# Re-phasing of the normalisation block pipeline (scale, split high, split low, residual write-back) across the vector, scalar and GPSIMD streams

A Trainium2 kernel in raw Bass, reviewed for correctness before it was run.

## The reference

~~~python
import math
import jax, jax.numpy as jnp
from jax import lax
import numpy as np
D_MODEL = 2048
BATCH = 1
SEQ = 256
DEPTH = 1
N_Q_HEADS = 32
N_KV_HEADS = 4
GROUP = N_Q_HEADS // N_KV_HEADS
HEAD_DIM = 64
ATTN_WIDTH = N_Q_HEADS * HEAD_DIM
KV_WIDTH = N_KV_HEADS * HEAD_DIM
WINDOW = 128
BLOCK = 128
NEG_INF = -1e30
N_BUCKETS = 32
MAX_DISTANCE = 128
LRU_WIDTH = D_MODEL
LRU_BLOCKS = 16
LRU_BLOCK_W = LRU_WIDTH // LRU_BLOCKS
CONV_WIDTH = 4
LRU_C = 8.0
D_FF = 4 * D_MODEL
EPS = 1e-6
IN_SPLITS = (LRU_WIDTH, LRU_WIDTH, ATTN_WIDTH, KV_WIDTH, KV_WIDTH, D_MODEL, D_MODEL)
IN_WIDTH = sum(IN_SPLITS)
def _rms_norm(x, g):
    xf = x.astype(jnp.float32)
    y = xf * lax.rsqrt(jnp.mean(xf * xf, axis=-1, keepdims=True) + EPS)
    return (y * g.astype(jnp.float32)).astype(x.dtype)
def _modulate(h, shift, scale):
    return h * (1.0 + scale[:, None, :]) + shift[:, None, :]
def _causal_depthwise_conv(x, w, b):
    s = x.shape[1]
    xp = jnp.pad(x, ((0, 0), (CONV_WIDTH - 1, 0), (0, 0)))
    y = b
    for k in range(CONV_WIDTH):
        y = y + xp[:, k:k + s] * w[k]
    return y
def _rg_lru(x, wa, ba, wx, bx, lam):
    b_, s, w = x.shape
    xb = x.reshape(b_, s, LRU_BLOCKS, LRU_BLOCK_W)
    r = jax.nn.sigmoid(jnp.einsum("bshi,hij->bshj", xb, wa).reshape(b_, s, w) + ba)
    i = jax.nn.sigmoid(jnp.einsum("bshi,hij->bshj", xb, wx).reshape(b_, s, w) + bx)
    log_a = -LRU_C * r.astype(jnp.float32) * jax.nn.softplus(-lam.astype(jnp.float32))
    a = jnp.exp(log_a)
    mult = jnp.sqrt(-jnp.expm1(2.0 * log_a))
    mult = jnp.where(jnp.arange(s)[None, :, None] == 0, 1.0, mult)
    u = mult * (i * x).astype(jnp.float32)
    def step(h, au):
        a_t, u_t = au
        h = a_t * h + u_t
        return h, h
    h0 = jnp.zeros((b_, w), jnp.float32)
    _, hs = lax.scan(step, h0, (jnp.swapaxes(a, 0, 1), jnp.swapaxes(u, 0, 1)))
    return jnp.swapaxes(hs, 0, 1).astype(x.dtype)
def _t5_causal_bucket(rel):
    max_exact = N_BUCKETS // 2
    relf = jnp.maximum(rel, 1).astype(jnp.float32)
    large = max_exact + (jnp.log(relf / max_exact) / math.log(MAX_DISTANCE / max_exact)
                         * (N_BUCKETS - max_exact)).astype(jnp.int32)
    large = jnp.minimum(large, N_BUCKETS - 1)
    return jnp.where(rel < max_exact, rel, large)
def _band_bias_and_mask(rel_bias, n_blocks):
    qi = jnp.arange(BLOCK)[:, None]
    ki = jnp.arange(2 * BLOCK)[None, :]
    rel = qi + BLOCK - ki
    bucket = _t5_causal_bucket(jnp.maximum(rel, 0))
    bias = jnp.transpose(rel_bias[bucket], (2, 0, 1)).astype(jnp.float32)
    bias = bias.reshape(N_KV_HEADS, GROUP, BLOCK, 2 * BLOCK)
    kpos = jnp.arange(n_blocks)[:, None, None] * BLOCK - BLOCK + ki[None]
    valid = (kpos >= 0) & (rel[None] >= 0) & (rel[None] < WINDOW)
    return bias, valid
def _swa_sink_attention(q, k, v, sinks, rel_bias):
    b_, s, _ = q.shape
    n = s // BLOCK
    bias, valid = _band_bias_and_mask(rel_bias, n)
    q = q.reshape(b_, n, BLOCK, N_KV_HEADS, GROUP, HEAD_DIM)
    def band(t):
        t = t.reshape(b_, s, N_KV_HEADS, HEAD_DIM)
        tp = jnp.pad(t, ((0, 0), (BLOCK, 0), (0, 0), (0, 0)))
        tp = tp.reshape(b_, n + 1, BLOCK, N_KV_HEADS, HEAD_DIM)
        return jnp.concatenate([tp[:, :-1], tp[:, 1:]], axis=2)
    kb, vb = band(k), band(v)
    logits = jnp.einsum("bnqkgd,bnskd->bnkgqs", q, kb,
                        preferred_element_type=jnp.float32) * (HEAD_DIM ** -0.5)
    logits = jnp.where(valid[None, :, None, None], logits + bias[None, None], NEG_INF)
    sink = sinks.astype(jnp.float32).reshape(N_KV_HEADS, GROUP)[None, None, :, :, None, None]
    m = jnp.maximum(jnp.max(logits, axis=-1, keepdims=True), sink)
    e = jnp.exp(logits - m)
    p = e / (jnp.sum(e, axis=-1, keepdims=True) + jnp.exp(sink - m))
    o = jnp.einsum("bnkgqs,bnskd->bnqkgd", p.astype(vb.dtype), vb)
    return o.reshape(b_, s, ATTN_WIDTH)
def first_inputs(seed: int = 0) -> dict:
    key = jax.random.key(seed)
    ks = jax.random.split(key, 24)
    f32 = jnp.float32
    L, D = DEPTH, D_MODEL
    def nrm(k, shape, scale):
        return jax.random.normal(k, shape, f32) * scale
    a_c = jax.random.uniform(ks[12], (L, LRU_WIDTH), f32, 0.9, 0.999)
    a0 = a_c ** (1.0 / LRU_C)
    lam = jnp.log(a0) - jnp.log1p(-a0)
    return {
        "x": nrm(ks[0], (BATCH, SEQ, D), 1.0),
        "c": nrm(ks[1], (BATCH, D), 1.0),
        "w_ada": nrm(ks[2], (L, D, 6 * D), 0.5 * D ** -0.5),
        "b_ada": nrm(ks[3], (L, 6 * D), 0.02),
        "norm1_g": 1.0 + nrm(ks[4], (L, D), 0.02),
        "w_in": nrm(ks[5], (L, D, IN_WIDTH), D ** -0.5),
        "conv_w": nrm(ks[6], (L, CONV_WIDTH, LRU_WIDTH), CONV_WIDTH ** -0.5),
        "conv_b": nrm(ks[7], (L, LRU_WIDTH), 0.02),
        "lru_wa": nrm(ks[8], (L, LRU_BLOCKS, LRU_BLOCK_W, LRU_BLOCK_W), LRU_BLOCK_W ** -0.5),
        "lru_ba": nrm(ks[9], (L, LRU_WIDTH), 0.02),
        "lru_wx": nrm(ks[10], (L, LRU_BLOCKS, LRU_BLOCK_W, LRU_BLOCK_W), LRU_BLOCK_W ** -0.5),
        "lru_bx": nrm(ks[11], (L, LRU_WIDTH), 0.02),
        "lru_lambda": lam,
        "w_lru_out": nrm(ks[13], (L, LRU_WIDTH, D), LRU_WIDTH ** -0.5),
        "w_attn_out": nrm(ks[14], (L, ATTN_WIDTH, D), ATTN_WIDTH ** -0.5),
        "attn_sinks": nrm(ks[15], (L, N_Q_HEADS), 1.0),
        "rel_bias": nrm(ks[16], (N_BUCKETS, N_Q_HEADS), 0.5),
        "w_out": nrm(ks[17], (L, D, D), D ** -0.5),
        "norm2_g": 1.0 + nrm(ks[18], (L, D), 0.02),
        "w_ff1": nrm(ks[19], (L, D, D_FF), D ** -0.5),
        "w_ff2": nrm(ks[20], (L, D_FF, D), D_FF ** -0.5),
        "final_g": 1.0 + nrm(ks[21], (D,), 0.02),
    }
def first_block(x, c, w_ada, b_ada, norm1_g, w_in, conv_w, conv_b, lru_wa, lru_ba, lru_wx,
              lru_bx, lru_lambda, w_lru_out, w_attn_out, attn_sinks, rel_bias, w_out,
              norm2_g, w_ff1, w_ff2, final_g):
    split_idx = list(np.cumsum(IN_SPLITS)[:-1])
    c_act = jax.nn.silu(c)
    for l in range(DEPTH):
        mod = jnp.dot(c_act, w_ada[l]) + b_ada[l]
        shift1, scale1, gate1, shift2, scale2, gate2 = jnp.split(mod, 6, axis=-1)
        h = _modulate(_rms_norm(x, norm1_g[l]), shift1, scale1)
        proj = jnp.einsum("bsd,de->bse", h, w_in[l])
        lru_x, lru_gate, q, k, v, g_a, g_b = jnp.split(proj, split_idx, axis=-1)
        xc = _causal_depthwise_conv(lru_x, conv_w[l], conv_b[l])
        rec = _rg_lru(xc, lru_wa[l], lru_ba[l], lru_wx[l], lru_bx[l], lru_lambda[l])
        y_a = jnp.einsum("bsw,wd->bsd", rec * jax.nn.gelu(lru_gate, approximate=True),
                         w_lru_out[l])
        att = _swa_sink_attention(q, k, v, attn_sinks[l], rel_bias)
        y_b = jnp.einsum("bsw,wd->bsd", att, w_attn_out[l])
        merged = jax.nn.sigmoid(g_a) * y_a + jax.nn.sigmoid(g_b) * y_b
        x = x + gate1[:, None, :] * jnp.einsum("bsd,de->bse", merged, w_out[l])
        h2 = _modulate(_rms_norm(x, norm2_g[l]), shift2, scale2)
        ff = jnp.square(jax.nn.relu(jnp.einsum("bsd,df->bsf", h2, w_ff1[l])))
        x = x + gate2[:, None, :] * jnp.einsum("bsf,fd->bsd", ff, w_ff2[l])
    return _rms_norm(x, final_g)
DEPTH_2 = 2
HEAD_DIM_2 = 128
H_FOX = 6
H_DSA = 6
H_MEM = 4
D_FOX = H_FOX * HEAD_DIM_2
D_DSA = H_DSA * HEAD_DIM_2
D_MEMG = H_MEM * HEAD_DIM_2
D_MIX = D_FOX + D_DSA + D_MEMG
IDX_HEADS = 16
IDX_DIM = 64
INDEX_TOPK = 256
N_MEM = 256
Q_BLOCK = 128
ROPE_THETA = 10000.0
LN_EPS = 1e-5
ALPHA = (2 * DEPTH_2) ** 0.25
BETA = (8 * DEPTH_2) ** -0.25
NEG = -1e30
SPLITS = (
    D_FOX, D_FOX, D_FOX, D_FOX, H_FOX,
    D_DSA, D_DSA, D_DSA, D_DSA,
    IDX_HEADS * IDX_DIM, IDX_DIM, IDX_HEADS,
    D_MEMG, D_MEMG,
)
N_IN = sum(SPLITS)
def rope(x, pos):
    d = x.shape[-1]
    half = d // 2
    inv_freq = ROPE_THETA ** (-jnp.arange(half, dtype=jnp.float32) / half)
    ang = pos.astype(jnp.float32)[:, None] * inv_freq[None, :]
    cos = jnp.cos(ang)[None, :, None, :].astype(x.dtype)
    sin = jnp.sin(ang)[None, :, None, :].astype(x.dtype)
    x1, x2 = x[..., :half], x[..., half:]
    return jnp.concatenate([x1 * cos - x2 * sin, x2 * cos + x1 * sin], axis=-1)
def to_blocks(a):
    b, s = a.shape[0], a.shape[1]
    return jnp.moveaxis(a.reshape(b, s // Q_BLOCK, Q_BLOCK, *a.shape[2:]), 1, 0)
def from_blocks(a):
    a = jnp.moveaxis(a, 0, 1)
    return a.reshape(a.shape[0], a.shape[1] * a.shape[2], *a.shape[3:])
def fox_attention(q, k, v, cum_logf):
    b, s, h, d = q.shape
    scale = d ** -0.5
    key_pos = jnp.arange(s)
    c_keys = jnp.transpose(cum_logf, (0, 2, 1))
    q_pos = key_pos.reshape(s // Q_BLOCK, Q_BLOCK)
    def one_block(args):
        qb, cb, tb = args
        sc = jnp.einsum('bqhd,bkhd->bhqk', qb, k).astype(jnp.float32) * scale
        sc = sc + (jnp.transpose(cb, (0, 2, 1))[:, :, :, None] - c_keys[:, :, None, :])
        causal = tb[:, None] >= key_pos[None, :]
        sc = jnp.where(causal[None, None], sc, NEG)
        p = jax.nn.softmax(sc, axis=-1).astype(v.dtype)
        return jnp.einsum('bhqk,bkhd->bqhd', p, v)
    out = lax.map(one_block, (to_blocks(q), to_blocks(cum_logf), q_pos))
    return from_blocks(out)
def dsa_attention(q, k, v, q_idx, k_idx, w_idx):
    b, s, h, d = q.shape
    topk = min(INDEX_TOPK, s // 4)
    scale = d ** -0.5
    idx_scale = IDX_DIM ** -0.5
    key_pos = jnp.arange(s)
    q_pos = key_pos.reshape(s // Q_BLOCK, Q_BLOCK)
    def one_block(args):
        qb, qib, wb, tb = args
        rel = jax.nn.relu(jnp.einsum('bqhi,bki->bqhk', qib, k_idx).astype(jnp.float32) * idx_scale)
        score = jnp.einsum('bqhk,bqh->bqk', rel, wb.astype(jnp.float32))
        causal = tb[:, None] >= key_pos[None, :]
        score = jnp.where(causal[None], score, NEG)
        _, sel = lax.top_k(score, topk)
        valid = sel <= tb[None, :, None]
        kg = jax.vmap(lambda kk, ii: kk[ii])(k, sel)
        vg = jax.vmap(lambda vv, ii: vv[ii])(v, sel)
        sc = jnp.einsum('bqhd,bqkhd->bhqk', qb, kg).astype(jnp.float32) * scale
        sc = jnp.where(jnp.transpose(valid, (0, 1, 2))[:, None], sc, NEG)
        p = jax.nn.softmax(sc, axis=-1).astype(vg.dtype)
        return jnp.einsum('bhqk,bqkhd->bqhd', p, vg)
    out = lax.map(one_block, (to_blocks(q), to_blocks(q_idx), to_blocks(w_idx), q_pos))
    return from_blocks(out)
def memory_attention(q, k_mem, v_mem):
    scale = q.shape[-1] ** -0.5
    sc = jnp.einsum('bshd,bmhd->bhsm', q, k_mem).astype(jnp.float32) * scale
    p = jax.nn.softmax(sc, axis=-1).astype(v_mem.dtype)
    return jnp.einsum('bhsm,bmhd->bshd', p, v_mem)
def layer_norm(z, g, b):
    zf = z.astype(jnp.float32)
    mu = jnp.mean(zf, axis=-1, keepdims=True)
    var = jnp.mean(jnp.square(zf - mu), axis=-1, keepdims=True)
    out = (zf - mu) * lax.rsqrt(var + LN_EPS) * g.astype(jnp.float32) + b.astype(jnp.float32)
    return out.astype(z.dtype)
def hybrid_layer(x, mem, w_in, b_forget, w_mem_kv, w_out, ln_gain, ln_bias):
    b, s, _ = x.shape
    pos = jnp.arange(s)
    h = jnp.einsum('bsd,dn->bsn', x, w_in)
    offsets = np.cumsum(SPLITS)[:-1].tolist()
    (fq, fk, fv, fg, f_logit,
     dq, dk, dv, dg,
     iq, ik, iw,
     mq, mg) = jnp.split(h, offsets, axis=-1)
    heads = lambda t, nh: t.reshape(b, s, nh, HEAD_DIM_2)
    log_f = jax.nn.log_sigmoid(f_logit.astype(jnp.float32) + b_forget.astype(jnp.float32))
    cum_logf = jnp.cumsum(log_f, axis=1)
    y_fox = fox_attention(heads(fq, H_FOX), heads(fk, H_FOX), heads(fv, H_FOX), cum_logf)
    y_fox = y_fox.reshape(b, s, D_FOX) * jax.nn.silu(fg)
    q_idx = rope(iq.reshape(b, s, IDX_HEADS, IDX_DIM), pos)
    k_idx = rope(ik.reshape(b, s, 1, IDX_DIM), pos)[:, :, 0, :]
    w_idx = iw * (IDX_HEADS ** -0.5)
    y_dsa = dsa_attention(rope(heads(dq, H_DSA), pos), rope(heads(dk, H_DSA), pos), heads(dv, H_DSA),
                          q_idx, k_idx, w_idx)
    y_dsa = y_dsa.reshape(b, s, D_DSA) * jax.nn.silu(dg)
    kv = jnp.einsum('bmd,dn->bmn', mem, w_mem_kv)
    k_mem, v_mem = jnp.split(kv, 2, axis=-1)
    m = mem.shape[1]
    y_mem = memory_attention(heads(mq, H_MEM), k_mem.reshape(b, m, H_MEM, HEAD_DIM_2),
                             v_mem.reshape(b, m, H_MEM, HEAD_DIM_2))
    y_mem = y_mem.reshape(b, s, D_MEMG) * jax.nn.silu(mg)
    y = jnp.concatenate([y_fox, y_dsa, y_mem], axis=-1)
    y = jnp.einsum('bsn,nd->bsd', y, w_out)
    return layer_norm(ALPHA * x + y, ln_gain, ln_bias)
def second_inputs(seed: int = 0) -> dict:
    key = jax.random.key(seed)
    ks = jax.random.split(key, 8)
    x = jax.random.normal(ks[0], (BATCH, SEQ, D_MODEL), jnp.float32)
    mem = jax.random.normal(ks[1], (BATCH, N_MEM, D_MODEL), jnp.float32)
    w_in = jax.random.normal(ks[2], (DEPTH_2, D_MODEL, N_IN), jnp.float32) * D_MODEL ** -0.5
    b_forget = 3.0 + 0.5 * jax.random.normal(ks[3], (DEPTH_2, H_FOX), jnp.float32)
    w_mem_kv = jax.random.normal(ks[4], (DEPTH_2, D_MODEL, 2 * D_MEMG), jnp.float32) * D_MODEL ** -0.5
    w_out = jax.random.normal(ks[5], (DEPTH_2, D_MIX, D_MODEL), jnp.float32) * (D_MIX ** -0.5) * BETA
    ln_gain = 1.0 + 0.05 * jax.random.normal(ks[6], (DEPTH_2, D_MODEL), jnp.float32)
    ln_bias = 0.02 * jax.random.normal(ks[7], (DEPTH_2, D_MODEL), jnp.float32)
    return {"x": x, "mem": mem, "w_in": w_in, "b_forget": b_forget, "w_mem_kv": w_mem_kv,
            "w_out": w_out, "ln_gain": ln_gain, "ln_bias": ln_bias}
def second_block(x, mem, w_in, b_forget, w_mem_kv, w_out, ln_gain, ln_bias):
    h = x
    for l in range(DEPTH_2):
        h = hybrid_layer(h, mem, w_in[l], b_forget[l], w_mem_kv[l], w_out[l], ln_gain[l], ln_bias[l])
    return h
def setup_inputs(seed=0):
    out = dict(first_inputs(seed))
    for name, value in second_inputs(seed + 1).items():
        if name != "x":
            out[name + "_2"] = value
    return out
def reference(
    x, c, w_ada, b_ada, norm1_g, w_in, conv_w, conv_b, lru_wa, lru_ba, lru_wx, lru_bx,
    lru_lambda, w_lru_out, w_attn_out, attn_sinks, rel_bias, w_out, norm2_g, w_ff1, w_ff2,
    final_g, mem_2, w_in_2, b_forget_2, w_mem_kv_2, w_out_2, ln_gain_2, ln_bias_2,
):
    x = first_block(
        x, c, w_ada, b_ada, norm1_g, w_in, conv_w, conv_b, lru_wa, lru_ba, lru_wx, lru_bx,
        lru_lambda, w_lru_out, w_attn_out, attn_sinks, rel_bias, w_out, norm2_g, w_ff1, w_ff2,
        final_g,
    )
    return second_block(
        x, mem_2, w_in_2, b_forget_2, w_mem_kv_2, w_out_2, ln_gain_2, ln_bias_2,
    )
_drawn_inputs = setup_inputs
def setup_inputs(seed=0):
    import zlib
    import numpy as np
    out = dict(_drawn_inputs(seed))
    spreads = {}
    factors = {'norm1_g': 8.0,
     'conv_b': 5.41,
     'lru_wa': 2.68,
     'lru_ba': 8.0,
     'lru_bx': 8.0,
     'attn_sinks': 8.0,
     'rel_bias': 3.42,
     'norm2_g': 5.761,
     'final_g': 2.689,
     'mem_2': 3.666,
     'b_forget_2': 40.752,
     'w_mem_kv_2': 3.523}
    for name, (base, spread) in spreads.items():
        noise = np.random.default_rng([zlib.crc32(name.encode()), seed]).standard_normal(out[name].shape)
        drawn = base * np.exp(spread * noise) if base else spread * noise
        out[name] = __import__('jax').numpy.asarray(drawn.astype(out[name].dtype))
    for name, factor in factors.items():
        out[name] = (out[name] * factor).astype(out[name].dtype)
    return out
~~~

## The kernel before

This version passed the check below.

Parts that the change does not touch are left out, as marked.

~~~python
import math
from collections import namedtuple
from contextlib import ExitStack
from dataclasses import dataclass, field
import numpy as np
import concourse.bass as bass
from concourse import mybir
F32 = mybir.dt.float32
F32R = mybir.dt.float32r
ALU = mybir.AluOpType
ACT = mybir.ActivationFunctionType
AX = mybir.AxisListType
D = 2048
S = 256
NB = D // 128
EPS = 1e-6
LN_EPS = 1e-5
ALPHA = 4 ** 0.25
NEG = -1e30
TAKEN = -3e38
SC1 = 64 ** -0.5
SC2 = 128 ** -0.5
# ... lines 23 to 25 left out
V_LNG, V_LNB, V_C, V_ADA, V_SINK, V_BF = 176, 208, 240, 256, 352, 384
V_END = 396
C_ONE, C_ID, C_DUP, C_SWAP, C_U = 0, 128, 256, 384, 512
C_COS128, C_SIN128, C_COS64, C_SIN64, C_END = 768, 1024, 1280, 1536, 1792
CH = 1024
NRAW = 10
NSP = 4
AHEAD = NSP - 1
PERM = [(b, 8 + b) if b < 8 else (8 + b, 16 + b) for b in range(16)]
# ... lines 35 to 292 left out
def mirrored(ap):
    a = [list(z) for z in ap.ap]
    step, n = a[-1]
    return bass.AP(tensor=ap.tensor, offset=ap.offset + step * (n - 1), ap=a[:-1] + [[-step, n]])
def v32(ap):
    return ap.bitcast(F32)
def pair(t, j):
# ... lines 300 to 303 left out
def _build(nc, ctx, d_x, d_mem, d_vec, d_cst, d_hot, d_relb, d_ada, d_lru, d_w, d_s2, d_out):
# ... lines 305 to 315 left out
    RES = at("RES", [128, NB, S], place(NB * S * 4))
    o_h = place(2 * NB * S * 4)
    Hhi, Hlo = at("Hhi", [128, NB, S], o_h, F32R), at("Hlo", [128, NB, S], o_h + 16384, F32R)
    o_a = place(4 * 16384)
    o_acc = place(4096)
# ... lines 321 to 328 left out
    TG = at("TG", [128, 4, 512], place(4 * 2048))
# ... lines 330 to 336 left out
    LP = at("LP", [128, 3, 2, S], o_lp)
    PT = at("PT", [128, 2, 4, 128], o_pt)
    BT = at("BT", [128, 2, 2, S], o_bt)
    SM = at("SM", [128, 4, 6, 2], o_sm)
    MX8 = at("MX8", [128, 2, 8], o_sm + 192)
    CS, SPH = at("CS", [128, NB], o_sm + 256), at("SPH", [128, NB], o_sm + 320)
    LPS = at("LPS", [128, 8, 16], o_lp)
    LW = [at(f"LW{c}", [128, CH], o_lp + 4096 * c if c < 3 else o_kv + 4096) for c in range(4)]
    hot, relb, gsb = at("hot", [32, 384], o_kv), at("relb", [32, 32], o_kv + 1536), at("gsb", [32, 384], o_kv + 2048)
    sumS, sumT = (LP[:, i, :, :].rearrange("p a s -> p (a s)") for i in range(2))
    Rv, R2, R3, R4 = (BT[:, i // 2, i % 2, :] for i in range(4))
    Rq = LP[:, 2, 0, :]
    acc = [at("acc0", [128, CH], o_acc), at("acc1", [128, CH], o_a)]
    KM, VM = at("KM", [128, 4, S], o_kv), at("VM", [128, 2, 512], o_kv + 4096)
    KT, VT = at("KT", [128, 2, S], o_kv), at("VT", [128, 2, 256], o_kv + 2048)
    XR = at("XR", [128, NB, S], o_a + 32768)
    AT, XC, AA, MM = (at(n, [128, NB, S], o_a + 16384 * i) for i, n in enumerate(("AT", "XC", "AA", "MM")))
    Zh, Zl = at("Zh", [128, NB, S], o_a + 16384, F32R), at("Zl", [128, NB, S], o_a + 32768, F32R)
    TB = at("TB", [128, NB, S], o_a + 16384)
    Gh, Gl = at("Gh", [128, NB, S], o_a, F32R), at("Gl", [128, NB, S], o_a + 32768, F32R)
    MH = [at("Mh0", [128, NB, S], o_a + 16384, F32R), at("Mh1", [128, NB, S], o_a + 16384, F32R)]
    ML = [at("Ml0", [128, NB, S], o_a + 49152, F32R), at("Ml1", [128, NB, S], o_a + 32768, F32R)]
    Fh = [at(f"Fh{i}", [128, 8, S], o_a + 32768 * i, F32R) for i in range(2)]
    Fl = [at(f"Fl{i}", [128, 8, S], o_a + 32768 * i + 8192, F32R) for i in range(2)]
    DQ, DK, DV = at("DQ", [128, 6, S], o_a), at("DK", [128, 6, S], o_a + 6144), at("DV", [128, 2, 768], o_a + 12288)
    FQ, FK, FV = (at("FQ", [128, 6, S], o_a + 18432), at("FK", [128, 6, S], o_a + 24576),
                  at("FV", [128, 2, 768], o_a + 30720))
    MQ, IQ = at("MQ", [128, 4, S], o_a + 36864), at("IQ", [128, 8, S], o_a + 40960)
    Y = at("Y", [128, NB, S], o_a + 49152)
    Yh, Yl = at("Yh", [128, NB, S], o_a + 49152, F32R), at("Yl", [128, NB, S], o_a, F32R)
    IK, SC = at("IK", [128, S], o_acc), at("SC", [128, 384], o_acc + 1024)
    TK, LF = at("TK", [128, 2, 22], o_acc + 2560), at("LF", [128, 2, 6], o_acc + 2752)
    CQ, SMALL = at("CQ", [128, 2, 6], o_acc + 2816), at("SMALL", [128, 6, 16], o_acc + 2880)
    bank = [nc.alloc_psum_tensor(f"bank{i}", [128, 512], F32) for i in range(3)]
    pS2 = nc.alloc_psum_tensor("pS2", [128, 2, 512], F32)
    pS = pS2[:, 0, :]
    pT, pO, pM = (nc.alloc_psum_tensor(f"p{i}", [128, 512], F32) for i in "TOM")
    banks = [bank[0], bank[1], bank[2], pS, pS2[:, 1, :], pO, pT]
    gdram = nc.dram_tensor("gtab", (32, 384), F32, kind="Internal").ap()
    def v(c, n=1):
        return vec[:, c:c + n]
    def tslot(b):
        return TG[:, 2 + (b // 2) % 2, (b % 2) * 256:(b % 2) * 256 + 256]
    def sem(name):
        return ctx.enter_context(nc.semaphore(f"s_{name}"))
# ... lines 382 to 393 left out
    s_mup, s_mu, s_sh, s_zc, s_zs, s_totz, s_td, s_cen, s_cenp = (
        sem(n) for n in ("mup", "mu", "sh", "zc", "zs", "totz", "td", "cen", "cenp"))
    s_xr, s_sl, s_slp, s_hh, s_h, s_hp = (sem(n) for n in ("xr", "sl", "slp", "hh", "h", "hp"))
    s_a1 = sem("a1")
    s_sp, s_gt, s_gsb, s_gms, s_pre, s_lg, s_lt, s_ls, s_lm, s_lu, s_la, s_sr, s_scan = (
# ... lines 399 to 428 left out
    FOLD = {g: n for n, g in enumerate((2, 0, 3, 1, 4, 5, 6, 7, 8, 9, 10, 11))}
# ... lines 430 to 438 left out
    for i, first in enumerate((0, 16, 20, 36, 52)):
        tensors[f"H{i + 1}"] = (Hhi, Hlo)
        ready[f"H{i + 1}"] = lambda kt, i=i, first=first: (s_h, first + (kt // 4 if i == 1 else kt) + 1)
    for i in range(2):
        tensors[f"M{i}"] = (MH[i], ML[i])
# ... lines 444 to 459 left out
    def job_heads(job, l):
        nk = 256 if job.kind == "mem" else 128 * (job.t + 1)
        Q, K, V = {"mem": (MQ, KM, VM), "dsa": (DQ, DK, DV), "fox": (FQ, FK, FV)}[job.kind]
# ... lines 463 to 485 left out
    for l in range(2):
        for name, dst, half, n0, count in (("iq", IQ, 32, 0, 4), ("dq", DQ, 64, 4, 3), ("dk", DK, 64, 7, 3)):
            for j in range(count):
                turned += 16 * (128 // half)
                ropes[name, count * l + j] = (dst, j, half, 10 * l + n0 + j, turned, l)
    plain = {"mq": (MQ, 2), "fq": (FQ, 3), "fk": (FK, 3)}
    by_token = {"dv": (DV, 3), "fv": (FV, 3)}
# ... lines 493 to 499 left out
    def sync(sp):
# ... lines 501 to 505 left out
        for b in range(1, NB, 2):
            sp.wait_ge(s_hh, 64 + b + 1)
            sp.dma_start(d_out[:, b - 1:b + 1, :], RES[:, b - 1:b + 1, :]).then_inc(s_out, 16)
        sp.wait_ge(s_out, 8 * 16)
    def tensor(pe):
# ... lines 511 to 683 left out
        def total_mean(l):
            yield from ticks(1)
            clear("T")
            for src, sem_, count in ((sumT, s_zs, 6 * (l + 1)), (pair(RES, 7), s_sh, 8 * (l + 1))):
                pe.wait_ge(sem_, count)
                for h in range(2):
# ... lines 690 to 693 left out
        def first_mean(l):
# ... lines 695 to 697 left out
            for n in range(4):
                ins = pe.matmul(pS[:, 0:256], ones, RES[:, n, :], start=(n == 0), stop=(n == 3), skip_group_check=True)
            ins.then_inc(s_mup, 1)
            held["S"] = (s_mu, l + 1)
# ... lines 702 to 779 left out
    def scalar(act):
# ... lines 781 to 805 left out
        def norm1(half):
            act.wait_ge(s_a1, half + 1)
            act.wait_ge(s_mod, FOLD[half] + 1)
            for b in range(8 * half, 8 * half + 8):
                act.wait_ge(s_xr, b // 2 + 1)
                act.activation(Hhi[:, b, :], XR[:, b, :], ACT.Identity, scale=A1v[:, b:b + 1],
                               bias=mod[:, b:b + 1]).then_inc(s_hh, 1)
        def gates(j, n):
            yield from ticks(n)
            if j == 0:
# ... lines 816 to 818 left out
                act.wait_ge(s_sp, 2)
                act.wait_ge(s_h, 16)
            for g, bk in ((0, pS), (1, pT)):
                act.wait_ge(s_lg, 2 * j + g + 1)
# ... lines 823 to 852 left out
        def weigh(a, jn, nk):
            L = LP[:, jn % 3, :, 0:nk]
# ... lines 855 to 884 left out
                        act.wait_ge(s_ixq, 16 * l + job.n + 1)
                        act.wait_ge(*lp_user[job.jn - 3])
                        act.activation(LP[:, job.jn % 3, :, 0:nk], pS2[:, :, 0:nk], ACT.Relu, scale=0.125).then_inc(s_ixr, 1)
                    elif job.a >= 0 and step == 2:
                        turned_out(job.a, job_heads(job, l)[0])
                    elif job.a >= 0 and step == 3:
                        b, q = Y0[job.kind] + 2 * job.b, slice(job.t * 128, job.t * 128 + 128)
                        act.wait_ge(s_pv, job.a + 1)
                        act.activation(Y[:, b:b + 2, q], pO[:, 0:256].rearrange("p (a q) -> p a q", a=2), ACT.Copy).then_inc(s_o, 1)
                yield
                for job, step in flight(l, advance):
                    if job.a >= 0 and step == 1:
                        weigh(job.a, job.jn, job_heads(job, l)[0])
                    elif job.a >= 0 and step == 0:
                        exps(job.a, job.jn, job_heads(job, l)[0], False)
                yield
        def gate(j):
            g0, g1, g2 = TG[:, 0, :], TG[:, 1, :], TG[:, 2, :]
            act.wait_ge(s_gb, j + 1)
            if j:
                act.wait_ge(s_ge, j)
            act.activation(g1, g0, ACT.Tanh).then_inc(s_gt2, 1)
            yield
            act.wait_ge(s_ge, j + 1)
            if j == 0:
                act.wait_ge(s_scan, NB)
            act.activation(pair(Zh, j), g2, ACT.Copy).then_inc(s_gf, 1)
        def att_split():
            for q in range(4):
                act.wait_ge(s_mm, sigb7.chunks[q] + 1)
                act.wait_ge(s_o, 32)
                act.activation(Hhi[:, 4 * q:4 * q + 4, :], AT[:, 4 * q:4 * q + 4, :], ACT.Copy).then_inc(s_ath, 1)
                yield
        def merged(j):
            act.wait_ge(s_yb, j + 1)
            if j == 0:
                act.wait_ge(s_h, 20)
            act.activation(pair(Gh, j), TG[:, 1, :], ACT.Copy, scale=0.5).then_inc(s_gh, 1)
            yield
        def squares(n, j, sem_, count):
            act.wait_ge(sem_, count)
            if j == 0:
                act.wait_ge(s_tr, (32, 32, 48, 64)[n])
                if n:
                    act.wait_ge(s_tot, n)
                act.activation(sumS, pair(RES, 0), ACT.Square).then_inc(s_sq, 1)
                return
            if j == 1:
                act.wait_ge(*((s_gl, 8), (s_f, 32), (s_y, 8), (s_y, 16))[n])
            if j >= 3:
                act.wait_ge(s_ss, 6 * n + j - 2)
            act.activation(TG[:, j % 2, :], pair(RES, j), ACT.Square).then_inc(s_sq, 1)
        def blocks(n, kind):
            for q in range(8):
                yield
                for b in (2 * q, 2 * q + 1):
                    act.wait_ge(s_sl, 16 * n + b + 1)
                    if kind == "mod":
                        ins = act.activation(Hhi[:, b, :], tslot(b), ACT.Identity, bias=mod[:, 48 + b:49 + b])
                    elif kind == "rms":
                        ins = act.activation(Hhi[:, b, :], RES[:, b, :], ACT.Copy)
                    elif kind == "ln":
                        ins = act.activation(Hhi[:, b, :], tslot(b), ACT.Identity, bias=v(V_LNB + b))
                    ins.then_inc(s_hh, 1)
        def norm(n):
            yield
            yield from ticks((0, 0, 4, 0)[n])
            act.wait_ge(s_inv, n + 2)
            act.activation(Rq if n == 3 else R4, R3, ACT.Sqrt).then_inc(s_root, 1)
            if n == 3:
                for b in range(NB):
                    act.wait_ge(s_sl, 48 + b + 1)
                    act.activation(RES[:, b, :], tslot(b), ACT.Identity, bias=v(V_LNB + 16 + b)).then_inc(s_hh, 1)
                return
            act.wait_ge(s_mm, past[("H2", "H3", "H4")[n]])
            if n == 0:
                act.wait_ge(s_mod, FOLD[7] + 1)
            yield from blocks(n, ("mod", "rms", "ln")[n])
        def small(l):
            yield from ticks(3)
            act.wait_ge(s_tkp, l + 1)
            act.activation(TK[:, :, :], pM[:, 0:172].rearrange("p (t c) -> p t c", t=2)[:, :, 64:86], ACT.Copy).then_inc(s_tk, 1)
            yield
            act.wait_ge(s_lx, l + 2)
            act.activation(SMALL[:, 1, 0:12], SMALL[:, 0, 0:12], ACT.Exp, scale=-1.0).then_inc(s_le, 1)
        def silu(j, n):
            l = n // 8
            yield from ticks(1)
            act.wait_ge(s_sb, n + 1)
            act.activation(pair(Yh, j), TG[:, 2, :], ACT.Copy).then_inc(s_yh, 1)
        def evac(un):
            ps, j, kind = banks[un.bank], un.j, un.kind
            if kind not in ("ya", "yb", "res", "y"):
                act.wait_ge(s_mm, un.chunks[-1] + 1)
            if kind == "lrux":
                for i in range(2):
                    b = 2 * j + i
                    ins = act.activation(XC[:, b, :], ps[:, i * 256:(i + 1) * 256], ACT.Identity, scale=v(V_CW + 48 + b),
                                         bias=v(V_CB + b))
                ins.then_inc(s_pre, 1)
            elif kind == "q":
                act.activation(pair(AT, j).rearrange("p (a q) -> p a q", q=128),
                               mirrored(ps[:, :].rearrange("p (a q) -> p a q", q=128)), ACT.Copy).then_inc(s_ev["q"], 1)
            elif kind == "k":
                act.activation(pair(KT, 0), ps[:, :], ACT.Copy).then_inc(s_ev["k"], 1)
            elif kind == "v":
                act.activation(VT[:, :, 0:256], ps[:, :].rearrange("p (t c) -> p t c", t=2), ACT.Copy).then_inc(s_ev["v"], 1)
            elif kind == "gate":
                if j:
                    act.wait_ge(s_gt2, j)
                else:
                    act.wait_ge(s_lm, 8)
                act.activation(TG[:, 0, :], ps[:, :], ACT.Square).then_inc(s_ga, 1)
                side.start(gate(j))
            elif kind == "siga":
                act.wait_ge(s_ge, j + 1)
                act.activation(pair(MM, j), ps[:, :], ACT.Tanh, scale=0.5).then_inc(s_ev["siga"], 1)
            elif kind == "sigb":
                act.wait_ge(s_mm, ya_end)
# ... lines 1004 to 1016 left out
            elif kind == "ff1":
# ... lines 1018 to 1020 left out
                else:
                    act.wait_ge(s_h, 36)
                    act.wait_ge(s_tot, 1)
                act.activation(a, ps[:, :], ACT.Relu).then_inc(s_ev["ff1"], 1)
# ... lines 1025 to 1033 left out
            elif kind in plain:
                dst, n = plain[kind]
                if kind == "mq" and j % 2 == 0:
                    act.wait_ge(s_mm, given["layer", j // 2])
                act.activation(pair(dst, j % n), ps[:, :], ACT.Copy).then_inc(s_ev[kind], 1)
            elif kind in by_token:
                dst, n = by_token[kind]
                act.activation(dst[:, :, j % n * 256:j % n * 256 + 256], ps[:, :].rearrange("p (t c) -> p t c", t=2),
                               ACT.Copy).then_inc(s_ev[kind], 1)
            elif kind == "small":
# ... lines 1044 to 1067 left out
        def centred(l, j):
            count = 8 * l + j + 1
            if j == 0:
                act.wait_ge(s_sh, count)
                act.wait_ge(s_tr, 48 + 16 * l)
                act.activation(sumT, pair(RES, 0), ACT.Copy).then_inc(s_zc, 1)
            squares(2 + l, j, s_sh, count)
        def centre_first(l):
# ... lines 1076 to 1079 left out
        act.dma_start(cst[:, 0:C_DUP], d_cst[:, 0:C_DUP]).then_inc(s_cst, 16)
        act.dma_start(RES[:, :, :], d_x).then_inc(s_x, 16)
        act.wait_ge(s_vec, 16)
        act.activation(LPS[:, 0, :], v(V_C, 16), ACT.Tanh, scale=0.5).then_inc(s_ac, 1)
        act.wait_ge(s_x, 16)
        for j in range(8):
            if j >= 2:
                act.wait_ge(s_st, j - 1)
            act.activation(TG[:, j % 2, :], pair(RES, j), ACT.Square).then_inc(s_sq, 1)
        act.wait_ge(s_inv, 1)
        act.activation(R4, R3, ACT.Sqrt).then_inc(s_root, 1)
# ... lines 1091 to 1126 left out
    def vector(dve):
        side, pos, vc = Agenda(), 0, Chain(s_vc)
        def low(i, el):
            dve.wait_ge(s_hi, split_no[i])
            if el.kind == "w":
                s, n = el.ord % NSP, el.n
                dve.tensor_tensor(wlo[:, s, 0:n], raw[el.slot][:, 0:n], v32(whi[:, s, 0:n]), ALU.subtract).then_inc(s_lo, 1)
            else:
                q = el.kt
                dve.tensor_tensor(ML[el.g][:, 4 * q:4 * q + 4, :], raw[el.slot][:, :].rearrange("p (b s) -> p b s", b=4),
                                  v32(MH[el.g][:, 4 * q:4 * q + 4, :]), ALU.subtract).then_inc(s_lo, 1)
        def columns(g):
            dve.wait_ge(s_fold, FOLD[g] + 1)
# ... lines 1140 to 1169 left out
        def root(n, eps, mean):
# ... lines 1171 to 1175 left out
            if mean:
                dve.wait_ge(s_vc, t)
                t = vc.add(dve.tensor_tensor(R2, R2, R3, ALU.subtract))
            dve.wait_ge(s_vc, t)
            dve.reciprocal(R3, R2).then_inc(s_inv, 1)
        def newton(n, r):
# ... lines 1182 to 1187 left out
            dve.wait_ge(s_vc, t)
            dve.tensor_tensor(Rv, r, R3, ALU.mult).then_inc(s_rv, 1)
        def norm1(half):
            c0 = 8 * half
# ... lines 1192 to 1194 left out
            for b in range(c0, c0 + 8):
                dve.wait_ge(s_hh, b + 1)
                dve.wait_ge(s_slp, b + 1)
                dve.tensor_tensor(Hlo[:, b, :], tslot(b), v32(Hhi[:, b, :]), ALU.subtract).then_inc(s_h, 1)
        def log1p_exp(e, d, s, q, p, k):
            dve.wait_ge(s_le, k)
# ... lines 1201 to 1333 left out
                            t_top[t] = vc.add(dve.match_replace(a, MX8[:, t, :], a, TAKEN))
                            if job.n == 7:
                                dve.wait_ge(s_vc, t_top[t])
                                dve.tensor_scalar(a, a, -2e38, NEG, ALU.is_ge, ALU.mult).then_inc(s_top, 1)
                    elif job.kind == "fox" and step == -1:
                        nk, k = 128 * (job.t + 1), job.n % 2
                        dve.wait_ge(s_fxp, 6 * l + job.n + 1)
                        dve.wait_ge(s_cq, l + 1)
                        for i in range(2):
                            h = 2 * job.b + i
                            ins = dve.tensor_scalar(BT[:, k, i, 0:nk], pM[:, i * 256:i * 256 + nk], -1.0,
                                                    CQ[:, job.t, h:h + 1], ALU.mult, ALU.add)
                        ins.then_inc(s_fxd, 1)
                    elif job.a >= 0 and step == 1:
                        inverse(job.a, False)
                yield
                for job, step in flight(l, advance):
                    if job.a < 0 or step:
                        continue
                    nk = 256 if job.kind == "mem" else 128 * (job.t + 1)
                    if job.kind == "mem":
                        bias = None
                    elif job.kind == "dsa":
                        dve.wait_ge(s_cau2, 2 * l + job.t + 1)
                        bias = over(sc_t[job.t], 2)
                    else:
                        dve.wait_ge(s_fxc, 6 * l + job.n + 1)
                        bias = BT[:, job.n % 2, :, 0:nk]
                    softmax(job.a, job.jn, nk, SC2, bias, None)
                yield
        def gate(j, ps):
            g1, g2 = TG[:, 1, :], TG[:, 2, :]
            dve.wait_ge(s_gt2, j + 1)
            dve.scalar_tensor_tensor(out=g1, in0=g1, scalar=1.0, in1=ps[:, :], op0=ALU.add, op1=ALU.mult).then_inc(s_ev["gate"], 1)
            dve.wait_ge(s_ev["gate"], j + 1)
            dve.wait_ge(s_scan, 2 * j + 2)
            if j:
                dve.wait_ge(s_gf, j)
            dve.scalar_tensor_tensor(out=g2, in0=g1, scalar=0.5, in1=pair(MM, j), op0=ALU.mult, op1=ALU.mult).then_inc(s_ge, 1)
            yield
            dve.wait_ge(s_gf, j + 1)
            dve.tensor_tensor(pair(Zl, j), g2, v32(pair(Zh, j)), ALU.subtract).then_inc(s_z, 1)
        def att_split():
            for q in range(4):
                dve.wait_ge(s_ath, q + 1)
                dve.tensor_tensor(Hlo[:, 4 * q:4 * q + 4, :], AT[:, 4 * q:4 * q + 4, :], v32(Hhi[:, 4 * q:4 * q + 4, :]),
                                  ALU.subtract).then_inc(s_h, 1)
                yield
        def merged(j):
            dve.wait_ge(s_gh, j + 1)
            dve.scalar_tensor_tensor(out=pair(Gl, j), in0=TG[:, 1, :], scalar=0.5, in1=v32(pair(Gh, j)), op0=ALU.mult,
                                     op1=ALU.subtract).then_inc(s_gl, 1)
            yield
        def blocks(n, kind, gain, shift):
            for q in range(9):
                yield
                for b in (2 * q - 2, 2 * q - 1):
                    if q:
                        dve.wait_ge(s_hh, 16 * (n + 1) + b + 1)
                        if kind == "rms":
                            ins = dve.tensor_tensor(Hlo[:, b, :], RES[:, b, :], v32(Hhi[:, b, :]), ALU.subtract)
                        else:
                            ins = dve.scalar_tensor_tensor(out=Hlo[:, b, :], in0=tslot(b), scalar=shift(b), in1=v32(Hhi[:, b, :]),
                                                           op0=ALU.add, op1=ALU.subtract)
                        ins.then_inc(s_h, 1)
                for b in (2 * q, 2 * q + 1):
                    if q < 8:
                        if kind == "ln" and b >= 4:
                            dve.wait_ge(s_hp, b - 3)
                        dst = RES[:, b, :] if kind == "rms" else tslot(b)
                        dve.scalar_tensor_tensor(out=dst, in0=RES[:, b, :], scalar=gain(b), in1=Rv, op0=ALU.mult,
                                                 op1=ALU.mult).then_inc(s_sl, 1)
        def centre(j):
            o = RES[:, 2 * j:2 * j + 2, :]
            dve.tensor_tensor(o, o, over(R4, 2), ALU.subtract).then_inc(s_cen, 1)
        def norm(n):
            yield
            if n < 2:
                root(n, EPS, False)
                newton(n, R4)
                dve.wait_ge(s_rv, n + 2)
                if n == 0:
                    dve.wait_ge(s_mod, FOLD[9] + 1)
                    t = vc.add(dve.scalar_tensor_tensor(out=A2v[:, :], in0=mod[:, 64:80], scalar=1.0, in1=v(V_N2, 16), op0=ALU.add,
                                                        op1=ALU.mult))
                    dve.wait_ge(s_vc, t)
                    yield from blocks(0, "mod", lambda b: A2v[:, b:b + 1], lambda b: mod[:, 48 + b:49 + b])
                else:
                    yield from blocks(1, "rms", lambda b: v(V_FG + b), None)
                return
            l = n - 2
            dve.wait_ge(s_totz, l + 1)
            dve.tensor_scalar(R4, pT[:, 0:256], 1.0 / D, None, ALU.mult).then_inc(s_td, 1)
            dve.wait_ge(s_td, l + 1)
            t = vc.add(dve.tensor_tensor(R3, R4, R4, ALU.mult))
            dve.wait_ge(s_vc, t)
            dve.wait_ge(s_tot, n + 1)
            if l == 0:
                for q in range(4):
                    yield
                    centre(2 * q)
                    centre(2 * q + 1)
                root(2, LN_EPS, True)
                newton(2, R4)
                dve.wait_ge(s_rv, 4)
                dve.wait_ge(s_cen, 8)
                yield from blocks(2, "ln", lambda b: v(V_LNG + b), lambda b: v(V_LNB + b))
                return
            root(3, LN_EPS, True)
            for j in range(5):
                centre(j)
            newton(3, Rq)
            dve.wait_ge(s_rv, 5)
            dve.wait_ge(s_cen, 13)
            for b in range(NB):
                if b == 10:
                    dve.wait_ge(s_cenp, 3)
                if b >= 4:
                    dve.wait_ge(s_hh, 64 + b - 3)
                dve.scalar_tensor_tensor(out=tslot(b), in0=RES[:, b, :], scalar=v(V_LNG + 16 + b), in1=Rv, op0=ALU.mult,
                                         op1=ALU.mult).then_inc(s_sl, 1)
        def small(l):
            g1, g2 = TG[:, 1, 0:256], TG[:, 2, 0:256]
            yield from ticks(2)
            dve.wait_ge(s_ikp, l + 1)
            if l:
                dve.wait_ge(s_hp, NB)
            t1 = vc.add(dve.tensor_tensor(g1, pM[:, 0:256], cst[:, C_COS64:C_COS64 + 256], ALU.mult))
            t2 = vc.add(dve.tensor_tensor(g2, pM[:, 256:512], cst[:, C_SIN64:C_SIN64 + 256], ALU.mult))
# ... lines 1463 to 1480 left out
        def rope(name, j):
            dst, b, half, r, count, l = ropes[name, j]
            g0, g1, g2 = (TG[:, i, :].rearrange("p (b s) -> p b s", b=2) for i in range(3))
            cos, sin = (C_COS64, C_SIN64) if half == 32 else (C_COS128, C_SIN128)
# ... lines 1485 to 1490 left out
            if r % 10 == 0:
                dve.wait_ge(s_mm, given["layer", l])
            dve.tensor_tensor(pair(dst, b), TG[:, 1, :], TG[:, 2, :], ALU.add).then_inc(s_rp, 1)
        def silu(un):
            l, j, n = un.j // 8, un.j % 8, un.n
# ... lines 1496 to 1504 left out
            dve.wait_ge(s_yh, n + 1)
            dve.tensor_tensor(pair(Yl, j), g2, v32(pair(Yh, j)), ALU.subtract).then_inc(s_y, 1)
        def shifted(l, j):
            o = RES[:, 2 * j:2 * j + 2, :]
            if j == 0:
                dve.wait_ge(s_mu, l + 1)
            dve.wait_ge(s_ev["y"], 8 * l + j + 1)
            dve.tensor_tensor(o, o, over(R2, 2), ALU.subtract).then_inc(s_sh, 1)
        def first_mean(l):
            yield
# ... lines 1515 to 1519 left out
        def evac(un):
# ... lines 1521 to 1561 left out
            elif kind == "res":
# ... lines 1563 to 1568 left out
                for i in range(2):
                    b = 2 * (j % 8) + i
                    ins = dve.scalar_tensor_tensor(out=RES[:, b, :], in0=ps[:, i * 256:(i + 1) * 256],
                                                   scalar=mod[:, gcol + b:gcol + b + 1], in1=RES[:, b, :], op0=ALU.mult, op1=ALU.add)
                ins.then_inc(s_ev["res"], 1)
            elif kind == "ff1":
                f = j // 4
                b = TG[:, 2 * (j % 2) + 1, :]
                dve.wait_ge(s_fh, j + 1)
                dve.tensor_tensor(pair(Fl[f % 2], j % 4), b, v32(pair(Fh[f % 2], j % 4)), ALU.subtract).then_inc(s_f, 1)
            elif kind == "small":
                side.start(small(j))
# ... lines 1581 to 1584 left out
            elif kind == "y":
                l, j = j // 8, j % 8
                dve.wait_ge(s_mm, un.chunks[-1] + 1)
                if l and j == 0:
                    dve.wait_ge(s_hp, NB)
                dve.scalar_tensor_tensor(out=pair(RES, j), in0=pair(RES, j), scalar=ALPHA, in1=ps[:, :], op0=ALU.mult,
                                         op1=ALU.add).then_inc(s_ev["y"], 1)
                if j == 1:
# ... lines 1593 to 1647 left out
    def gpsimd(pool):
# ... lines 1649 to 1659 left out
        def norm1(half):
            pool.wait_ge(s_a1, half + 1)
            pool.wait_ge(s_mod, FOLD[half] + 1)
            for b in range(8 * half, 8 * half + 8):
                pool.wait_ge(s_xr, b // 2 + 1)
                if b >= 4:
                    pool.wait_ge(s_h, b - 3)
                pool.tensor_scalar(tslot(b), XR[:, b, :], A1v[:, b:b + 1], mod[:, b:b + 1], ALU.mult, ALU.add).then_inc(s_slp, 1)
        def load_bias(b):
            for i, h in enumerate(PERM[b]):
# ... lines 1670 to 1688 left out
                        for t in (0, 1):
                            if job.n == 0:
                                pool.wait_ge(s_ix, 16 * l + 8 * t + 8)
                                causal(sc_t[t], t, 128 * (t + 1), 1, s_cau)
                            else:
                                pool.wait_ge(s_top, 2 * l + t + 1)
                                causal(sc_t[t], t, 128 * (t + 1), 1, s_cau2)
                    elif job.kind == "fox" and step == -1:
                        nk = 128 * (job.t + 1)
                        pool.wait_ge(s_fxd, 6 * l + job.n + 1)
                        causal(BT[:, job.n % 2, :, 0:nk], job.t, nk, 2, s_fxc)
                yield from ticks(2)
        def squares(n, j):
            if 1 <= j < 7:
                if j == 1:
                    pool.wait_ge(s_sq, 9 + 8 * n)
                pool.wait_ge(s_sq, 8 + 8 * n + j + 1)
                if j > 1:
                    pool.wait_ge(s_ss, 6 * n + j - 1)
                pool.tensor_tensor(sumS, sumS, TG[:, j % 2, :], ALU.add).then_inc(s_ss, 1)
        def centred(l, j):
            if 1 <= j < 7:
                if j == 1:
                    pool.wait_ge(s_zc, l + 1)
                else:
                    pool.wait_ge(s_zs, 6 * l + j - 1)
                pool.wait_ge(s_sh, 8 * l + j + 1)
                pool.tensor_tensor(sumT, sumT, pair(RES, j), ALU.add).then_inc(s_zs, 1)
            squares(2 + l, j)
        def centre_first(l):
            yield from ticks(2)
            centred(l, 1)
        def rope(name, j):
            dst, b, half, r, count, l = ropes[name, j]
            g0, g2 = TG[:, 0, :], TG[:, 2, :]
            pool.wait_ge(s_ev[name], j + 1)
            if r % 10 == 0:
                pool.wait_ge(s_ik, l + 1)
            else:
                pool.wait_ge(s_rp, r)
            for p in range(0, 128, 2 * half):
                pool.dma_start(g2[p:p + half, :], g0[p + half:p + 2 * half, :]).then_inc(s_rot, 16)
                pool.dma_start(g2[p + half:p + 2 * half, :], g0[p:p + half, :]).then_inc(s_rot, 16)
        def norm(n):
            yield
            if n == 3:
                pool.wait_ge(s_td, 2)
                pool.wait_ge(s_tot, 4)
                for j in (5, 6, 7):
                    o = RES[:, 2 * j:2 * j + 2, :]
                    pool.tensor_tensor(o, o, over(R4, 2), ALU.subtract).then_inc(s_cenp, 1)
            elif n == 2:
                yield from ticks(4)
                for q in range(8):
                    yield
                    for b in (2 * q, 2 * q + 1):
                        pool.wait_ge(s_sl, 32 + b + 1)
                        pool.tensor_scalar(RES[:, b, :], tslot(b), ones[:, 0:1], v(V_LNB + b), ALU.mult, ALU.add).then_inc(s_hp, 1)
        pool.dma_start(hot[:, :], d_hot).then_inc(s_hot, 16)
        pool.dma_start(relb[:, :], d_relb).then_inc(s_hot, 16)
        pool.wait_ge(s_rv, 1)
        for j in range(8):
            pool.tensor_tensor(XR[:, 2 * j:2 * j + 2, :], RES[:, 2 * j:2 * j + 2, :], over(Rv, 2), ALU.mult).then_inc(s_xr, 1)
        feed(2 * NB + 1)
        for st in steps:
            if st[0] == "mark":
                if st[1] == "norm1":
                    norm1(st[2])
                elif st[1] == "bias":
                    pool.wait_ge(s_gsb, 1)
                    pool.memset(gsb[:, 0:128], NEG).then_inc(s_gms, 1)
                    pool.memset(gsb[:, 256:384], NEG).then_inc(s_gms, 1)
                    pool.wait_ge(s_gms, 2)
                    pool.dma_start(gdram, gsb[:, :]).then_inc(s_g, 16)
                elif st[1] == "lru_weights":
                    pool.wait_ge(s_h, 16)
                    pool.wait_ge(s_sp, 2)
                    for c in range(4):
                        pool.dma_start(LW[c][:, :], d_lru[c]).then_inc(s_lw, 16)
                elif st[1] == "att":
                    side.start(attention())
                elif st[1] == "att_split" or st[1] == "drain":
                    side.flush()
                elif st[1] == "norm":
                    if st[2] == 1:
                        i = max(i for i, el in enumerate(stream) if el.slot == 5)
                        pool.wait_ge(s_freed[done[i][0]], done[i][1])
                        pool.dma_start(cst[:, C_DUP:], d_cst[:, C_DUP:]).then_inc(s_cst2, 16)
                    side.start(norm(st[2]))
                elif st[1] == "jobs":
                    side.start(layer_jobs(st[2]))
                continue
            if st[0] != "unit":
                continue
            un = st[1]
            for c in range(un.nkc):
                feed(un.ahead[c])
                if c < un.nkc - 1:
                    side.tick()
            if un.part == "open":
                continue
            if un.kind == "res" and (un.n < 8 or un.n >= 64):
                squares(un.n // 64, un.j % 8)
            elif un.kind in ("iq", "dq", "dk"):
                rope(un.kind, un.j)
            elif un.kind == "y" and un.j % 8 == 1:
                side.start(centre_first(un.j // 8))
            elif un.kind == "y" and un.j % 8 > 1:
                centred(un.j // 8, un.j % 8)
            side.tick()
        side.flush()
    with nc.Block() as block:
        block.tensor(tensor)
# ... lines 1802 to 1833 left out
def kernel(**inp):
# ... lines 1835 to 1873 left out
    for name, z in o.items():
        arrays[f"in_{name}"] = z
        ap[name] = nc.dram_tensor(f"in_{name}", z.shape, _mybir.dt.from_np(z.dtype), kind="ExternalInput").ap()
    out = nc.dram_tensor("out_0", (128, NB, S), F32, kind="ExternalOutput").ap()
# ... lines 1878 to 1884 left out
~~~

## The change

The change deepens the pipeline that turns a normalised residual into the high and low halves of the next matmul operand. VectorE scales the first two block pairs as soon as the Newton step has produced `Rv`, and from then on it stays two pairs ahead of the split, using all four `tslot` quarters. ScalarE and GPSIMD do their first pair in the same tick and yield after each pair instead of before it. Each `Hhi`/`Hlo` block should be ready about one tick earlier, so the following projections start sooner.

~~~diff
--- before.py
+++ after.py
@@ -935,18 +935,18 @@
                 act.wait_ge(s_ss, 6 * n + j - 2)
             act.activation(TG[:, j % 2, :], pair(RES, j), ACT.Square).then_inc(s_sq, 1)
         def blocks(n, kind):
             for q in range(8):
-                yield
                 for b in (2 * q, 2 * q + 1):
                     act.wait_ge(s_sl, 16 * n + b + 1)
                     if kind == "mod":
                         ins = act.activation(Hhi[:, b, :], tslot(b), ACT.Identity, bias=mod[:, 48 + b:49 + b])
                     elif kind == "rms":
                         ins = act.activation(Hhi[:, b, :], RES[:, b, :], ACT.Copy)
-                    elif kind == "ln":
+                    else:
                         ins = act.activation(Hhi[:, b, :], tslot(b), ACT.Identity, bias=v(V_LNB + b))
                     ins.then_inc(s_hh, 1)
+                yield
         def norm(n):
             yield
             yield from ticks((0, 0, 4, 0)[n])
             act.wait_ge(s_inv, n + 2)
@@ -1384,26 +1384,29 @@
             dve.scalar_tensor_tensor(out=pair(Gl, j), in0=TG[:, 1, :], scalar=0.5, in1=v32(pair(Gh, j)), op0=ALU.mult,
                                      op1=ALU.subtract).then_inc(s_gl, 1)
             yield
         def blocks(n, kind, gain, shift):
-            for q in range(9):
+            def scaled(q):
+                for b in (2 * q, 2 * q + 1):
+                    if kind == "ln" and b >= 4:
+                        dve.wait_ge(s_hp, b - 3)
+                    dst = RES[:, b, :] if kind == "rms" else tslot(b)
+                    dve.scalar_tensor_tensor(out=dst, in0=RES[:, b, :], scalar=gain(b), in1=Rv, op0=ALU.mult,
+                                             op1=ALU.mult).then_inc(s_sl, 1)
+            scaled(0)
+            scaled(1)
+            for q in range(8):
                 yield
-                for b in (2 * q - 2, 2 * q - 1):
-                    if q:
-                        dve.wait_ge(s_hh, 16 * (n + 1) + b + 1)
-                        if kind == "rms":
-                            ins = dve.tensor_tensor(Hlo[:, b, :], RES[:, b, :], v32(Hhi[:, b, :]), ALU.subtract)
-                        else:
-                            ins = dve.scalar_tensor_tensor(out=Hlo[:, b, :], in0=tslot(b), scalar=shift(b), in1=v32(Hhi[:, b, :]),
-                                                           op0=ALU.add, op1=ALU.subtract)
-                        ins.then_inc(s_h, 1)
                 for b in (2 * q, 2 * q + 1):
-                    if q < 8:
-                        if kind == "ln" and b >= 4:
-                            dve.wait_ge(s_hp, b - 3)
-                        dst = RES[:, b, :] if kind == "rms" else tslot(b)
-                        dve.scalar_tensor_tensor(out=dst, in0=RES[:, b, :], scalar=gain(b), in1=Rv, op0=ALU.mult,
-                                                 op1=ALU.mult).then_inc(s_sl, 1)
+                    dve.wait_ge(s_hh, 16 * (n + 1) + b + 1)
+                    if kind == "rms":
+                        ins = dve.tensor_tensor(Hlo[:, b, :], RES[:, b, :], v32(Hhi[:, b, :]), ALU.subtract)
+                    else:
+                        ins = dve.scalar_tensor_tensor(out=Hlo[:, b, :], in0=tslot(b), scalar=shift(b), in1=v32(Hhi[:, b, :]),
+                                                       op0=ALU.add, op1=ALU.subtract)
+                    ins.then_inc(s_h, 1)
+                if q < 6:
+                    scaled(q + 2)
         def centre(j):
             o = RES[:, 2 * j:2 * j + 2, :]
             dve.tensor_tensor(o, o, over(R4, 2), ALU.subtract).then_inc(s_cen, 1)
         def norm(n):
@@ -1739,12 +1742,12 @@
                     pool.tensor_tensor(o, o, over(R4, 2), ALU.subtract).then_inc(s_cenp, 1)
             elif n == 2:
                 yield from ticks(4)
                 for q in range(8):
-                    yield
                     for b in (2 * q, 2 * q + 1):
                         pool.wait_ge(s_sl, 32 + b + 1)
                         pool.tensor_scalar(RES[:, b, :], tslot(b), ones[:, 0:1], v(V_LNB + b), ALU.mult, ALU.add).then_inc(s_hp, 1)
+                    yield
         pool.dma_start(hot[:, :], d_hot).then_inc(s_hot, 16)
         pool.dma_start(relb[:, :], d_relb).then_inc(s_hot, 16)
         pool.wait_ge(s_rv, 1)
         for j in range(8):
~~~

## The check

The check is the build for the chip, then a run in the instruction-level simulator with its race detector on. The run must end, and the outputs must be finite and agree with the reference within bounds. The ways it can end:

A. it passes
B. a data race: two accesses to the same memory (SBUF, PSUM or DRAM) that nothing orders, a PSUM bank conflict among them
C. a semaphore race: a wait that different increments can meet, or an increment or clear that is not ordered with a wait and can change what the wait sees
D. deadlock or hang: instructions wait on each other for ever, whether the build finds the cycle, the simulator stops, or the run times out
E. NaN or inf turns up in an output or on the way
F. wrong values: finite, but they differ from the reference by more than the check allows
G. a read of memory that was never written or still holds another tile's data, or an access out of bounds
H. the build refuses the kernel: no space, an operand or instruction that the hardware rules do not allow, or a check of the builder such as low-precision accumulation
I. the chip stops the program with an error

## The review, before the run

**Coverage and counts.** `scaled(0)`, `scaled(1)`, then `scaled(q + 2)` for q = 0..5 covers pairs 0..7. That is 16 increments of `s_sl` per norm, as before. The loop `for q in range(8)` gives 16 increments of `s_h`. ScalarE gives 16 of `s_hh`, and GPSIMD gives 16 of `s_hp` in norm 2. The bases `16 * n`, `16 * (n + 1)` and `32 + b + 1` therefore still fit. Each of these semaphores has a single incrementing engine here.

**Slots of `tslot` (b mod 4).** `scaled(q + 2)` overwrites the quarters of blocks 2q and 2q+1.
- ScalarE's read is closed by `dve.wait_ge(s_hh, 16 * (n + 1) + b + 1)`, taken for both blocks just before.
- GPSIMD's read in norm 2 is closed by `dve.wait_ge(s_hp, b - 3)`. Block 4 waits for 1, which is block 0's write-back.
- VectorE's own `Hlo` read of block 2q comes two instructions before the overwrite, with no wait on `s_h`. Formerly a wait on a later `s_hh` lay between them. This is a write after a read on one in-order engine. The Trainium skill (VectorE: DVE Perf Modes) warns of a read after a write without a semaphore, and says that an op normally starts after the previous pipe empties. The order should hold, unless the detector demands a semaphore for this direction too.

**Read after write on VectorE.** `Hlo` reads the `tslot` or `RES` block that VectorE itself wrote. The wait on `s_hh` covers it, because ScalarE waited on `s_sl` for that block. `scaled(0)` reads `Rv`, `A2v` and the centred `RES`. The waits on `s_rv`, on `s_vc` for `A2v`, and `dve.wait_ge(s_cen, 8)` all precede `blocks`.

**Earlier first write of TG rows 2 and 3.** The visible squares use `TG[:, j % 2, :]`, rows 0 and 1 only. By the time `Rv` exists, VectorE has heard from ScalarE through the root. PE's totals and GPSIMD's partial sums lie behind the inverse. In ff1, ScalarE's evacuation still waits for `s_h` 36 before reusing TG. In layer 1, `small` waits for all of `s_hp`.

**Ticks, norms 0 and 1.** ScalarE does pair q at tick q+1. `scaled(0)` and `scaled(1)` are at tick 1, and `scaled(q)` for q ≥ 2 is at tick q. VectorE's `Hlo(q)` is at tick q+2, after `Hhi(q)` at q+1. ScalarE already waited at tick 1 for `s_inv` from VectorE's tick 1, so the same-tick wait on `s_sl` adds no cycle.

**Ticks, norm 2.** VectorE centres at ticks 2 to 5 and then emits two pairs at tick 5. ScalarE and GPSIMD resume at tick 5 after `ticks(4)` and do pair q at tick q+5. `scaled(q)` for q ≥ 2 is at tick q+4 and needs write-back q−2, at GPSIMD tick q+3. That slack was two ticks and is now one. A hang would need GPSIMD's `feed` at one chunk to depend on a VectorE split at least two chunks later. The ahead counts are hidden, but nothing visible suggests it.

**`RES`.** In the rms case the scaling is in place and runs further ahead. ScalarE's squares are complete before the inverse. In norm 2, GPSIMD writes `RES[:, b, :]` only after `s_sl` for that block, so after VectorE has read it. The reused `Hhi` is still guarded by `act.wait_ge(s_mm, past[...])`, and `Hlo` follows `s_hh`.

**Generators, shapes, numerics.** `scaled` contains no yield and executes at the call. VectorE's generator has one yield fewer; the other two have the same number. The `else` branch still serves only "ln". Operands and arithmetic are unchanged, and every slot is written before it is read. Norm 3 does not use `blocks`.

**Least trusted place:** the `Hlo` read of `tslot(b)` followed at once by `scaled(q + 2)` on VectorE. After it comes the shorter GPSIMD slack in norm 2.

Chances: A 73%, B 14%, C 1%, D 7%, E 1%, F 2%, G 1%, H 1%, I 0%.

Forecast: A

## The result

The version failed with a data race.

~~~text
RaceCondition: Single-core race (core 0)
WRITE(TG_58) without proper synchronization with prior op READ(TG_58) which is DVE instruction #897, but this WRITE is only synchronized with DVE instructions through #893.
Prior Instruction I-30738 : DVE TensorScalarPtr wait:S[s_hh]>=17 out=[dt.float32r@Hlo_53_set:[[4096, 128], [1, 256]]] in=[dt.float32@TG_58_set+1024:[[2048, 128], [1, 256]], dt.float32@mod_55_set+48:[[96, 128], [1, 1]], dt.float32@Hhi_52_set:[[4096, 128], [1, 256]]] op0=AluOpType.add reverse0=False op1=AluOpType.subtract reverse1=False apply_transpose=False is_tensor_scalar_addr=False is_scalar_tensor_tensor=True is_tensor_tensor_scan=False negate_second_output=False  update:S[s_h]++1
Current Instruction I-30741 : DVE TensorScalarPtr out=[dt.float32@TG_58_set+1024:[[2048, 128], [1, 256]]] in=[dt.float32@RES_51_set+1024:[[4096, 128], [1, 256]], dt.float32@A2v_57_set+4:[[16, 128], [1, 1]], dt.float32@BT_72_set:[[1024, 128], [1, 256]]] op0=AluOpType.mult reverse0=False op1=AluOpType.mult reverse1=False apply_transpose=False is_tensor_scalar_addr=False is_scalar_tensor_tensor=True is_tensor_tensor_scan=False negate_second_output=False  update:S[s_sl]++1
  Fi
~~~

## The repair

A later version passed the same check. Against the failing version:

~~~diff
--- before.py
+++ after.py
@@ -1381,20 +1381,22 @@
                 yield
         def merged(j):
             dve.wait_ge(s_gh, j + 1)
             dve.scalar_tensor_tensor(out=pair(Gl, j), in0=TG[:, 1, :], scalar=0.5, in1=v32(pair(Gh, j)), op0=ALU.mult,
                                      op1=ALU.subtract).then_inc(s_gl, 1)
             yield
         def blocks(n, kind, gain, shift):
             def scaled(q):
                 for b in (2 * q, 2 * q + 1):
-                    if kind == "ln" and b >= 4:
-                        dve.wait_ge(s_hp, b - 3)
+                    if kind != "rms" and b >= 4:
+                        dve.wait_ge(s_h, 20 + 16 * n + b - 3)
+                        if kind == "ln":
+                            dve.wait_ge(s_hp, b - 3)
                     dst = RES[:, b, :] if kind == "rms" else tslot(b)
                     dve.scalar_tensor_tensor(out=dst, in0=RES[:, b, :], scalar=gain(b), in1=Rv, op0=ALU.mult,
                                              op1=ALU.mult).then_inc(s_sl, 1)
             scaled(0)
             scaled(1)
             for q in range(8):
                 yield
                 for b in (2 * q, 2 * q + 1):
                     dve.wait_ge(s_hh, 16 * (n + 1) + b + 1)
~~~

## Why

**The fault.** In VectorE's `blocks`, `scaled(q + 2)` now follows directly on the splits of pair q. In the "mod" and "ln" kinds it writes the same `tslot` quarters that those splits read. Program order on VectorE is all that orders the read before the write, and the check does not accept that as ordering.

**Placing the message.**
- The prior instruction waits for `S[s_hh]>=17` and adds one to `s_h`. With `16 * (n + 1) + b + 1` that is n = 0, b = 0: the `Hlo` split of block 0. It reads TG at element 1024.
- The current instruction reads `RES` at element 1024 and `A2v` at element 4. At 256 elements per block that is b = 4, the first op of `scaled(2)`, issued in trip q = 0.
- `tslot(0)` and `tslot(4)` are both `TG[:, 2, 0:256]`, and row 2 of a `[128, 4, 512]` tile starts at element 1024.

**Why nothing orders them.** In the failing version VectorE emits scaled 0, 1, 2, 3, then Hlo 0, Hlo 1, then scaled 4, 5.
- The last wait before scaled 4 is `s_hh` ≥ 18.
- ScalarE's 18th increment rests on its wait for `s_sl` ≥ 2, which vouches for scaled 1.
- Scaled 1 was issued before Hlo 0, so the wait says nothing about Hlo 0 having finished.

Hence the write is synchronised only through an instruction that precedes the read.

**Why the old order passed.** It emitted Hlo 0, Hlo 1, scaled 2, scaled 3, then Hlo 2, Hlo 3, scaled 4.
- Hlo 2 waits for `s_hh` ≥ 19, which rests on `s_sl` ≥ 3, the completion of scaled 2.
- Scaled 2 came after Hlo 0 and Hlo 1 on VectorE, so its increment came back through ScalarE as proof that they were done.

The old phase thus carried the slot release implicitly. Running two pairs ahead removed it.

**Other places.** By the same count every trip q = 0..5 of "mod" and of "ln" lacks the order. In "ln", the wait on `s_hp` reaches back only to scaled b − 4, which also precedes the split. The message reports only the n = 0 case, so the "ln" case was not seen failing. The "rms" kind writes `RES[:, b, :]`, a different block each time, and reuses no slot.

**The repair.** The curing line is `dve.wait_ge(s_h, 20 + 16 * n + b - 3)` under `kind != "rms" and b >= 4`.
- The `first` values 20 and 52 are the `s_h` bases for n = 0 and n = 2.
- For b = 4, n = 0 the wait is for 21, the increment of Hlo 0. For b = 15 it is for 32, the increment of Hlo 11, the previous user of that quarter.
- The awaited increment always belongs to a VectorE instruction earlier in program order, so this wait cannot deadlock.

It is a real ordering of the write behind the completed read, not a silencing. The wait on `s_hp` is only moved inside the new `if`. It still guards GPSIMD's read of the slot and has the same condition as before.

The moved yields on ScalarE and GPSIMD and the `else` in place of `elif kind == "ln"` have nothing to do with the fault. The repair leaves them, and that version passed.

**Not settled.** **The number.** #893 is scaled 1, the instruction that the wait for `s_sl` ≥ 2 vouches for; VectorE instructions emitted between the ticks are left out here.

## On a chip

Not settled: the Trainium skill page "VectorE: DVE Perf Modes" measures stale data for a read after a write between consecutive DVE ops without a semaphore, and measures nothing for a write after a read. That page also says the next op normally waits for the pipe to empty, though an op that is not held starts earlier, and here one other VectorE op lies between each such read and its overwrite. Harm is therefore not shown, and it may be that only the checker objects.

## The review in hindsight

The review found the exact pair and named it least trusted, but chose A. The step that went wrong is: "This is a write after a read on one in-order engine. [...] The order should hold, unless the detector demands a semaphore for this direction too." It took program order on one engine as enough and left the condition open.

The sentence before held the way to close it: "Formerly a wait on a later `s_hh` lay between them." What that wait carried was not counted. In the old order it rested on `s_sl` ≥ 3, from an instruction after Hlo 0, so the passing version did have a semaphore chain from the read to the overwrite. In the new order `s_hh` ≥ 18 rests on `s_sl` ≥ 2, from an instruction before Hlo 0, so the chain is gone.

The three bullets on `tslot` closed ScalarE's and GPSIMD's reads with a line of code, but VectorE's own read with none. The tick analysis, the counts and the `RES` reasoning were not contradicted by the run or by the repair.

## What to carry to other kernels

When a loop is re-phased so that a producer runs further ahead, recheck every slot reuse, including the case where the slot's last reader and its next writer sit on the same engine. Follow each wait that lies between the read and the overwrite back to the increments it vouches for, and see whether one of them belongs to the read itself or to a later compute instruction of the reader's engine; here none did, and the race detector saw no order in spite of program order. In the repair, a wait on the reader's own completion semaphore, with the count of the slot's previous user, put the overwrite behind that read; reads of the slot by other engines that no such chain of waits covers, such as GPSIMD's in "ln", still need a wait.
